# A change to a kernel

A Trainium2 kernel in raw Bass. Each change is traced through the code before it is run; then its result is given, and at the end why.

## The inputs

From the reference program:

~~~python
D_MODEL = 1024
BATCH = 1
SEQ = 512
DEPTH = 1
MIX_WIDTH = D_MODEL
HEAD_DIM = 64
ATT_WIDTH = MIX_WIDTH // 2
ATT_HEADS = ATT_WIDTH // HEAD_DIM
IDX_HEADS = 4
IDX_DIM = HEAD_DIM
TOPK_MAX = 256
Q_BLOCK = 128
ROPE_THETA = 10000.0
INDEXER_SCALE = (IDX_HEADS ** -0.5) * (IDX_DIM ** -0.5)
SSD_WIDTH = MIX_WIDTH - ATT_WIDTH
SSD_HEAD_DIM = 64
SSD_HEADS = SSD_WIDTH // SSD_HEAD_DIM
SSD_GROUPS = 2
D_STATE = 64
CONV_WIDTH = 4
CONV_CH = SSD_WIDTH + 2 * SSD_GROUPS * D_STATE
CHUNK = 128
N_GROUPS_MOE = 4
EXPERTS_PER_GROUP = 4
N_EXPERTS = N_GROUPS_MOE * EXPERTS_PER_GROUP
TOP_K_IN_GROUP = 2
EXPERT_FF = 256
ALPHA = (2 * DEPTH) ** 0.25
BETA = (8 * DEPTH) ** -0.25
LN_EPS = 1e-5
IN_SPLIT_SIZES = (ATT_WIDTH, HEAD_DIM, HEAD_DIM, IDX_HEADS * IDX_DIM, IDX_DIM, IDX_HEADS, SSD_WIDTH, CONV_CH, SSD_HEADS)
IN_WIDTH = sum(IN_SPLIT_SIZES)
IN_SPLIT_POINTS = tuple(int(v) for v in np.cumsum(IN_SPLIT_SIZES)[:-1])
DEPTH_2 = 2
MEM_LEN = 256
RNN_WIDTH = D_MODEL
def setup_inputs(seed=0):
    out = dict(first_inputs(seed))
    for name, value in second_inputs(seed + 1).items():
        if name != "x":
            out[name + "_2"] = value
    return out
def setup_inputs(seed=0):
    import zlib
    import numpy as np
    out = dict(_drawn_inputs(seed))
    spreads = {}
    factors = {'conv_b': 5.777,
     'b_route_group': 18.599,
     'b_route_expert': 8.0,
     'conv_b_2': 6.6,
     'b_rg_2': 200.0,
     'b_ig_2': 64.0,
     'sinks_2': 24.508}
    for name, (base, spread) in spreads.items():
        noise = np.random.default_rng([zlib.crc32(name.encode()), seed]).standard_normal(out[name].shape)
        drawn = base * np.exp(spread * noise) if base else spread * noise
        out[name] = jnp.asarray(drawn.astype(out[name].dtype))
    for name, factor in factors.items():
        out[name] = (out[name] * factor).astype(out[name].dtype)
    return out
~~~

## The kernel

This version passes the check below. Parts that the changes do not touch are left out, as marked.

~~~python
from contextlib import ExitStack
import numpy as np
import concourse.bass as bass
from concourse import mybir
ALU = mybir.AluOpType
ACT = mybir.ActivationFunctionType
F32 = mybir.dt.float32
F32R = mybir.dt.float32r
I32 = mybir.dt.int32
AX = mybir.AxisListType
P = 128
T = 512
NT = T // P
D = 1024
KD = D // P
# ... lines 16 to 21 left out
EXPERTS, GROUPS, FF1 = 16, 4, 256
# ... lines 23 to 27 left out
Q_HEADS2, KV_HEADS2, X_HEADS = 16, 2, 4
FF2 = 2816
# ... lines 30 to 36 stand in the diff
SLABS = L_BASE + LAYERS * N_LAYER
PER_GROUP = EXPERTS // GROUPS
SPILL = 3
BLOCKS = GROUPS + SPILL
# ... lines 41 to 48 stand in the diff
PHASE_SEMS = (
    "params_landed",
# ... lines 51 to 71 left out
    "chunk_products", "state_ready",
    "gate_in", "gate_exp",
# ... lines 74 to 80 stand in the diff
    "r_done", "i_done", "i_used", "tanh_done", "decay_done", "mult2", "mult", "gelu_done",
)
def tables():
# ... lines 84 to 102 left out
    c["cmask"] = np.where(j <= i, 0.0, NEG).astype(np.float32)
    c["cmask_t"] = np.where(j >= i, 0.0, NEG).astype(np.float32)
# ... lines 105 to 110 stand in the diff
    c["cos1"] = np.cos(ang1).T[np.arange(P) % 32].astype(np.float32)
    c["sin1"] = np.sin(ang1).T[np.arange(P) % 32].astype(np.float32)
# ... lines 113 to 117 left out
    return np.ascontiguousarray(np.concatenate([c[n] for n, _ in CONSTS], axis=1))
def build(nc, A, out):
    KB = 1024
    top = [(nc.sbuf_base + 63) // 64 * 64]
    def place(name, shape, dtype=F32, offset=None):
        size = 4 * int(np.prod(shape[1:]))
        if offset is None:
            offset, top[0] = top[0], (top[0] + size + 63) // 64 * 64
# ... lines 126 to 135 stand in the diff
    const = place("const", [P, NCONST])
    gain = place("gain", [P, 2, D])
    gain_f = place("gain_f", [P, 2, KD])
# ... lines 139 to 146 left out
    rdev = place("rdev", [P, NT])
    shift = place("shift", [P, NT])
# ... lines 149 to 155 stand in the diff
    short = place("short", [P, 1])
    sp = place("sp", [P, 8, 32])
# ... lines 158 to 164 left out
    route_b = place("route_b", [P, 20])
    rt = place("rt", [P, NT, 64])
    slots = place("slots", [P, 8])
    slot_no = nc.alloc_sbuf_tensor_at("slot_no", [P, NT], I32, offset=top[0])
    spill_no = nc.alloc_sbuf_tensor_at("spill_no", [P, SPILL], I32, offset=top[0] + 32)
    top[0] += 64
    spill = place("spill", [P, 8, 4])
    arena = top[0]
    consts = {}
    at = 0
    for name, width in CONSTS:
        consts[name] = const[:, at:at + width]
        at += width
    ident = consts["ident"]
    ps = nc.alloc_psum_tensor("ps", [P, 8, 512], F32)
# ... lines 180 to 192 left out
    narrow_f = place("narrow_f", [20, T], F32, 64)
# ... lines 194 to 200 left out
    xsk = place("xsk", [P, NT, 512], F32, 16)
    sq = place("sq", [P, 512], F32, 24)
# ... lines 203 to 224 stand in the diff
    kr = place("kr", [P, T], F32, 16)
    ks = place("ks", [P, 4, T], F32, 40)
# ... lines 227 to 271 left out
    with ExitStack() as ctx:
        def sem(name):
            return ctx.enter_context(nc.semaphore(name))
        s = {name: sem(name) for name in PHASE_SEMS}
# ... lines 276 to 278 left out
        raw_landed = [sem(f"raw_landed{i}") for i in range(RING)]
        hi_done, lo_done, slab_used = sem("hi_done"), sem("lo_done"), sem("slab_used")
        arrived, stored, start, loads_begun = sem("arrived"), sem("stored"), sem("start"), sem("loads_begun")
        first_landed, x_landed = sem("first_landed"), [sem("x_landed0"), sem("x_landed1")]
# ... lines 283 to 289 stand in the diff
            def __init__(self):
                self.n, self.base, self.turns, self.looped = 0, 0, 0, False
# ... lines 292 to 297 left out
        def view(w):
            return w.rearrange("(k p) n -> p k n", p=P)
# ... lines 300 to 306 stand in the diff
            w = view(A["w_in"][0])
            for c0, n in ((Q0, 256), (Q0 + 256, 256), (KV0, 256), (IQ0 + 128, 196)):
                yield from f_pair(w, c0, n)
            for c0 in (XBC0, XBC0 + 256, XBC0 + 512):
                yield from f_pair(w, c0)
# ... lines 312 to 319 stand in the diff
            w = view(A["w_in_2"][l])
            for c0 in [KK0, *range(QQ0, KK0, 256)]:
# ... lines 322 to 336 left out
            for p in range(2):
                yield from f_pair(branch, 256 * p)
# ... lines 339 to 357 stand in the diff
            def load(src):
                slot = slab.n % RING
                if slab.looped or slab.n >= RING:
                    sync.wait_ge(lo_done, slab.at(1 - RING))
                    if slab.looped:
                        sync.sem_inc(loads_begun, 1)
                k, n = src.shape[1], src.shape[2]
                sync.dma_start(w_raw[:, slot, :k * n].rearrange("p (k n) -> p k n", k=k), src)\
                    .then_inc(raw_landed[slot], 16)
                slab.n += 1
            for src in slabs_first():
# ... lines 369 to 380 stand in the diff
                w = A[name][0]
                return w[PER_GROUP * b + j] if b < GROUPS else w[bass.ds(spilled[b - GROUPS] * PER_GROUP + j, 1)][0]
            def load_up(u, half):
                ks_ = slice(4 * half, 4 * half + 4)
# ... lines 385 to 388 left out
                load_pair(pair_of(u, 2), w[:, 0:1, :], w[:, 1:2, :])
            def load_block(b):
# ... lines 391 to 419 stand in the diff
            def low(slot, value):
                pool.wait_ge(hi_done, value)
                pool.tensor_tensor(w_lo[:, slot, :], w_raw[:, slot, :], w_hi[:, slot, :].bitcast(F32),
                                   ALU.subtract).then_inc(lo_done, 1)
# ... lines 424 to 426 left out
                    .then_inc(cleared, 16)
            for n in range(N_FIRST):
# ... lines 429 to 435 stand in the diff
                pool.indirect_dma_start(ysum[:, t, :], None, ys, bass.IndirectOffsetOnAxis(slot_no[:, t:t + 1], 0))\
                    .then_inc(gathered, 16)
# ... lines 438 to 442 left out
        def _(pe):
            slab, phase = Count(), Count()
            used_later = [False]
            def mm(o, a, b, first=True, last=True, inc=None):
                ins = pe.matmul(o, a, b, start=first, stop=last)
                if inc is not None:
                    assert not used_later[0]
                    ins.then_inc(s[inc], 1)
                elif used_later[0]:
                    ins.then_inc(slab_used, 1)
                    used_later[0] = False
                return ins
            def flip(o, a, inc=None):
                n = a.shape[0]
                ins = pe.transpose(o, a, ident[:n, :n])
                if inc is not None:
                    assert not used_later[0]
                    ins.then_inc(s[inc], 1)
                elif used_later[0]:
                    ins.then_inc(slab_used, 1)
                    used_later[0] = False
            def flush():
                if used_later[0]:
                    pe.drain().then_inc(slab_used, 1)
                    used_later[0] = False
# ... lines 468 to 481 left out
            def three_t(o, xh, xl, wh, wl, first, last, inc=None):
                mm(o, xh, wh, first, False)
                mm(o, xh, wl, False, False)
                return mm(o, xl, wh, False, last, inc)
# ... lines 486 to 525 left out
            def narrow(bank, width, follow=False):
                slot = take()
                for k in range(KD):
                    col = k * width
                    if follow:
                        pe.wait_ge(s["lo_ready"], k + 1)
                    three(ps[:, bank, :], w_hi[:, slot, col:col + P], w_lo[:, slot, col:col + P], x_hi[:, k, :],
                          x_lo[:, k, :], k == 0, k == KD - 1, "narrow_products" if k == KD - 1 else None)
                used_later[0] = True
            def narrow_to_tokens(bank, width):
                pe.wait_ge(s["narrow_copied"], 1)
                for t in range(NT):
                    flip(ps[:, bank, t * 32:t * 32 + width], narrow_f[0:width, t * P:t * P + P],
                         "narrow_products" if t == NT - 1 else None)
# ... lines 540 to 675 left out
            to_features(ot1)
# ... lines 677 to 697 stand in the diff
                    pe.wait_ge(s["block_lo"], b + 1)
# ... lines 699 to 710 stand in the diff
                else:
# ... lines 712 to 718 left out
            def down(u):
# ... lines 720 to 723 left out
                pe.wait_ge(s["pair_lo"], n + 1)
                for k in range(2):
                    fk = slice(k * P, k * P + P)
# ... lines 727 to 741 stand in the diff
                    gate_and_up(step, 1)
                    if step % PER_GROUP == 2 and step // PER_GROUP + 1 < BLOCKS:
# ... lines 744 to 749 left out
            with pe.Fori(0, LAYERS) as l:
# ... lines 751 to 760 left out
                def turn(source, evacuated):
                    bank = small_bank()
                    pe.wait_ge(s["evacuated"], evacuated)
# ... lines 764 to 768 left out
                pe.wait_ge(s["evacuated"], 2)
# ... lines 770 to 915 left out
        def _(act):
            slab, phase = Count(), Count()
            links = [0]
            def link(ins):
                links[0] += 1
                ins.then_inc(s["act_link"], 1)
                act.wait_ge(s["act_link"], links[0])
            def barrier():
                act.drain().then_inc(arrived, 1)
                act.wait_ge(go[phase.n % 2], 1)
                act.drain()
                phase.n += 1
                links[0] = 0
            def split(count):
                for _ in range(count):
                    n = slab.n
                    act.wait_ge(raw_landed[n % RING], slab.turns * 16 + 16 * (n // RING + 1))
                    if slab.looped or n >= RING:
                        act.wait_ge(slab_used, slab.at(1 - RING))
                    act.activation(w_hi[:, n % RING, :], w_raw[:, n % RING, :], ACT.Copy).then_inc(hi_done, 1)
                    slab.n += 1
            def load(*pairs):
                for dst, src in pairs:
                    act.dma_start(dst, src).then_inc(s["params_landed"], 16)
            def high_parts(hi, nt=T, affine=None, base=0):
                for k in range(KD):
                    act.wait_ge(s["transposed"], base + k + 1)
                    if affine is None:
# ... lines 944 to 953 stand in the diff
                    act.wait_ge(s["maxima"], u + 1)
                    if u >= 4:
                        act.wait_ge(s["values_read"], u - 3)
                    for h in range(2):
                        act.activation(sc[:, u % 2, h, 0:w], sc[:, u % 2, h, 0:w], ACT.Exp,
                                       bias=nmax[:, u % 4, h:h + 1], accum_out=den[:, u % 4, h:h + 1])\
                           .then_inc(s["probs"], 1)
                exps(0)
                for u, unit in enumerate(units):
# ... lines 963 to 972 left out
                    else:
                        act.wait_ge(s["probs_t"], u + 1)
                        src = ps[:, 4 + u % 2, :].rearrange("p (h n) -> p h n", h=2)
                        act.activation(pt[:, u % 2, :, 0:w], src[:, :, 0:w], ACT.Copy)\
                           .then_inc(s["probs_t_copied"], 1)
            def softplus(e, x, log, u):
                act.wait_ge(s["sp_in"], 1)
                act.activation(e, x, ACT.Exp, scale=-1.0).then_inc(s["sp_exp"], 1)
# ... lines 981 to 987 left out
            def normalise_tiles():
                def normalise(t):
                    act.wait_ge(s["shift_ready"], t + 1)
                    act.activation(res[:, t, :], res[:, t, :], ACT.Identity, scale=rdev[:, t:t + 1],
                                   bias=shift[:, t:t + 1]).then_inc(s["normalised"], 1)
# ... lines 993 to 997 left out
            def norm_high_parts(base=0):
                high_parts(x_hi, affine=lambda k: (gain_f[:, 0, k:k + 1], gain_f[:, 1, k:k + 1]), base=base)
# ... lines 1000 to 1051 left out
            act.wait_ge(s["params_landed"], 16 * 6)
            split(1)
            barrier()
            for c in range(6):
                act.activation(xc1[:, c, :], pf[:, 8 + c, :], ACT.Identity, scale=taps[:, 3, c:c + 1],
                               bias=tap_bias[:, c:c + 1]).then_inc(s["taps0"], 1)
            act.activation(head_in[:, 3, :], head_in[:, 1, :], ACT.Exp).then_inc(s["gate_exp"], 1)
# ... lines 1059 to 1062 left out
            for c in range(4):
                act.wait_ge(s["transposed"], c + 1)
                act.activation(xt1[:, :, c * P:c * P + P], ps[:, c, :].rearrange("p (t n) -> p t n", t=NT),
                               ACT.Copy).then_inc(s["tokens_x"], 1)
# ... lines 1067 to 1069 left out
            act.activation(dec[:, 4, :], dec[:, 0, :], ACT.Exp).then_inc(s["decays"], 1)
            act.activation(dec[:, 5, :], dec[:, 3, :], ACT.Exp).then_inc(s["decays"], 1)
            act.activation(dec_t[:, :], dec[:, 2, :], ACT.Exp).then_inc(s["decays"], 1)
# ... lines 1073 to 1081 left out
            barrier()
            high_parts(oh1, affine=lambda k: (1.0, 0.0) if k < 4 else (norm_w[:, k - 4:k - 3], 0.0))
# ... lines 1084 to 1108 stand in the diff
                    act.wait_ge(s["both_full"], PER_GROUP * (b - 1))
                act.activation(xb_h[:, b % 2, :].rearrange("p (a n) -> p a n", a=2), ps[:, 5:7, :], ACT.Copy)\
                   .then_inc(s["block_hi"], 1)
            def block_store(b):
                act.wait_ge(s["down_done"], PER_GROUP * (b + 1))
                if b:
                    act.wait_ge(block_stored, 16 * b)
                act.activation(yb[:, :].rearrange("p (a n) -> p a n", a=2), ps[:, 2:4, :], ACT.Copy)\
# ... lines 1117 to 1126 stand in the diff
                if u >= 2:
                    act.wait_ge(s["hidden_unit"], u - 1)
                act.activation(esg[:, u % 2, :], ps[:, u % 2, 0:256], ACT.Silu).then_inc(s["silu_unit"], 1)
# ... lines 1130 to 1137 left out
                act.activation(eh[:, u % 2, :], ps[:, 4, 0:256], ACT.Copy).then_inc(s["hidden_h"], 1)
                if step + 1 < UNITS:
                    pair_high(pair_of(step + 1, 0))
                    pair_high(pair_of(step + 1, 1))
# ... lines 1142 to 1148 stand in the diff
                slab.enter(l * N_LAYER, l * (N_LAYER // RING))
                end = slab.n + N_LAYER
# ... lines 1151 to 1158 left out
                act.wait_ge(s["params_landed"], 16 * 6)
                softplus(lam[:, 2, :], lam[:, 1, :], lam[:, 4, :], lam[:, 3, :])
                for j in range(10):
                    act.wait_ge(s["products"], NT + j + 1)
                    dst = qf[:, j - 2, :] if j >= 2 else (kr[:, :] if j == 0 else vr[:, :])
                    act.activation(dst, ps[:, (j % 6), :], ACT.Copy).then_inc(s["evacuated"], 1)
                    if j % 2:
                        split(2)
                for x in range(len(UNITS2) + 4):
                    if x < len(UNITS2):
                        w = width2(UNITS2[x])
                        act.wait_ge(s["maxima"], x + 1)
                        for h in range(2):
                            act.activation(sc2[:, x % 4, h, 0:w + 1], sc2[:, x % 4, h, 0:w + 1], ACT.Exp,
                                           bias=nmax[:, x % 4, h:h + 1], accum_out=den[:, x % 4, h:h + 1])\
                               .then_inc(s["probs"], 1)
                    u = x - 1
                    if 0 <= u < len(UNITS2):
                        w = width2(UNITS2[u])
                        act.wait_ge(s["sums_inverted"], u + 1)
                        act.activation(sc2[:, u % 4, 1, 0:w], sc2[:, u % 4, 1, 0:w], ACT.Copy,
                                       scale=rden[:, u % 4, 1:2]).then_inc(s["divided_too"], 1)
                    u = x - 2
                    if 0 <= u < len(UNITS2):
# ... lines 1183 to 1186 left out
                        src = ps[:, 4 + u % 2, :].rearrange("p (h n) -> p h n", h=2)
# ... lines 1188 to 1321 left out
                act.wait_ge(s["params_landed"], 16 * 8)
# ... lines 1323 to 1327 left out
        def _(dve):
            phase = Count()
            links = [0]
            def link(ins):
                links[0] += 1
                ins.then_inc(s["dve_link"], 1)
                dve.wait_ge(s["dve_link"], links[0])
            def barrier():
                dve.wait_ge(arrived, 2)
                dve.drain()
# ... lines 1338 to 1340 left out
                dve.drain().then_inc(go[phase.n % 2], 1)
                phase.n += 1
                links[0] = 0
            def low_parts(hi, lo, source, nt=T, base=0):
                for k in range(KD):
                    dve.wait_ge(s["hi_ready"], base + k + 1)
                    dve.tensor_tensor(lo[:, k, 0:nt], source(k), hi[:, k, 0:nt].bitcast(F32), ALU.subtract)\
# ... lines 1348 to 1355 stand in the diff
                return v.unsqueeze(2).broadcast_to([v.shape[0], v.shape[1], n])
            def attention(units, width, sc, mask_of, scale, out_of, by_head=False):
                def front(u):
# ... lines 1359 to 1363 left out
                    dst, src = sc[:, u % 2, :, 0:w], ps[:, 2 * (u % 2):2 * (u % 2) + 2, 0:w]
                    mask = mask_of(unit)
                    if mask is None:
                        dve.tensor_scalar(dst, src, scale, None, ALU.mult).then_inc(s["scores_read"], 1)
# ... lines 1368 to 1371 left out
                    dve.tensor_reduce(high, dst, AX.X, ALU.max, negate=True).then_inc(s["maxima"], 1)
# ... lines 1373 to 1473 left out
                link(dve.tensor_tensor(ix[:, i - 1, w - P:w], ix[:, i - 1, w - P:w], consts["cmask"], ALU.add))
            link(dve.tensor_copy(mb[:, 0, 0:P], consts["cmask"]))
# ... lines 1476 to 1535 left out
            for c in range(NT):
# ... lines 1537 to 1551 left out
                for g in range(S_GROUPS):
                    ins = dve.tensor_tensor(heads(yt[:, 256 * g:256 * g + 256], 4), heads(ps[:, 5 + 2 * g, 0:256], 4),
# ... lines 1554 to 1564 left out
            dve.wait_ge(s["deviation"], 1)
            link(dve.reciprocal(rdev[:, :], dev[:, :]))
# ... lines 1567 to 1585 stand in the diff
                link(dve.tensor_reduce(best, logits, AX.X, ALU.max))
                link(dve.tensor_tensor(onehot, logits, one4(best, 4), ALU.is_equal))
# ... lines 1588 to 1595 left out
            dve.tensor_tensor(g_exp, g_log, one4(g_max, 4), ALU.subtract).then_inc(s["gate_in"], 1)
# ... lines 1597 to 1601 left out
            dve.tensor_tensor(total, before[:, NT - 1, :], g_hot[:, NT - 1, :], ALU.add).then_inc(s["group_hot"], 1)
            dve.wait_ge(s["counted"], 1)
            upto, of_group, spare = spill[:, 0, :], spill[:, 1, :], spill[:, 2, :]
            place_no, tmp4 = slots[:, 0:4], rt[:, :, 40:44]
# ... lines 1606 to 1620 left out
            link(dve.tensor_tensor(slots[:, 4:8], slots[:, 4:8], over, ALU.mult))
            link(dve.tensor_tensor(place_no, place_no, slots[:, 4:8], ALU.add))
# ... lines 1623 to 1633 stand in the diff
                link(dve.tensor_tensor(e_tmp, rt[:, :, 4 + 4 * g:8 + 4 * g], one4(rt[:, :, 28 + g:29 + g], 4), ALU.mult))
                link(dve.tensor_tensor(e_log, e_log, e_tmp, ALU.add))
            m1, m2, hot1, hot2, e12 = rt[:, :, 21:22], rt[:, :, 22:23], rt[:, :, 40:44], rt[:, :, 44:48], rt[:, :, 52:53]
            first_of_best(e_log, m1, hot1)
            link(dve.tensor_scalar(e_tmp, hot1, NEG, None, ALU.mult))
# ... lines 1639 to 1644 stand in the diff
            link(dve.tensor_scalar(w1, e12, 1.0, None, ALU.add))
            link(dve.tensor_tensor(w1, w1, gsum, ALU.mult))
            link(dve.reciprocal(w1, w1))
# ... lines 1648 to 1670 stand in the diff
                dve.wait_ge(s["silu_unit"], u + 1)
# ... lines 1672 to 1679 left out
                dve.tensor_tensor(el[:, u % 2, :], ps[:, 4, 0:256], eh[:, u % 2, :].bitcast(F32), ALU.subtract)\
                   .then_inc(s["hidden_l"], 1)
# ... lines 1682 to 1687 stand in the diff
                dve.scalar_tensor_tensor(res[:, t, :], res[:, t, :], ALPHA1, ysum[:, t, :], ALU.mult, ALU.add)\
                   .then_inc(s["summed"], 1)
# ... lines 1690 to 1696 stand in the diff
                softplus_end(lam[:, 0, :], lam[:, 2, :], lam[:, 3, :], lam[:, 4, :], lam[:, 5, :], lam[:, 6, :])
# ... lines 1698 to 1700 left out
                def turn(n, raw, dst):
# ... lines 1702 to 1706 left out
                    dve.tensor_tensor(dst, vbuf[:, 0, :], vbuf[:, 1, :], ALU.add).then_inc(s["turned"], 1)
# ... lines 1708 to 1770 left out
                for j in range(8):
                    dve.wait_ge(s["taps0"], j + 1)
                    for back in (1, 2, 3):
                        ins = dve.scalar_tensor_tensor(xc2[:, j, back:T], t4[:, j % 4, 0:T - back],
# ... lines 1775 to 1791 left out
                def low(j):
                    dve.wait_ge(s["hi_ready"], 8 + j + 1)
# ... lines 1794 to 1805 left out
                for p in range(4):
                    b = 4 * (p % 2)
                    for c in range(2):
                        j = 2 * p + c
                        dve.wait_ge(s["evacuated"], j + 1)
# ... lines 1811 to 1814 left out
                        dve.tensor_tensor(mg[:, j, :], mg[:, j, :], vbuf[:, c, :], ALU.add).then_inc(s["chunk_ready"], 1)
                    for j in (2 * p, 2 * p + 1):
                        dve.wait_ge(s["hi_ready"], j + 1)
# ... lines 1818 to 1824 stand in the diff
                attention(UNITS3, width3, sc3, lambda unit: None, 256 ** -0.5,
# ... lines 1826 to 1832 stand in the diff
                    for p in range(n // 2):
# ... lines 1834 to 1858 left out
            dve.wait_ge(s["normalised"], NT)
            residual_gain()
            dve.drain().then_inc(finished, 1)
# ... lines 1862 to 1887 left out
~~~

## The check

Each version is built for the chip and then run in the instruction-level simulator with its race detector on. The run must end, and the outputs must be finite and agree with the reference within bounds. A version can fail by a data race, a semaphore race, a deadlock, NaN or inf, wrong values, a read of memory that it has not written, or a refusal by the build. The simulator fills memory that was never written with NaN and refuses most reads of bytes that still belong to an earlier tile.

## Change 1, to the kernel above

~~~diff
--- before.py
+++ after.py
@@ -30,7 +30,7 @@
 XR0, GR0, QQ0, KK0, VV0, GRNN0, GATT0 = 0, 1024, 2048, 3072, 3200, 3328, 4352
 SLAB, RING = 1024, 3
 TAIL = 2
-N_FIRST = 28
+N_FIRST = 27
 N_LAYER = 168
 FF_HALVES = ((0, 12), (12, 10))
 L_BASE = N_FIRST
@@ -41,8 +41,9 @@
 UNITS = BLOCKS * PER_GROUP
 ROW = D + PER_GROUP
 PAIR = 2 * SLAB
+RAWS, SPLITS = 6, 4
 CONSTS = [("ident", 128), ("rot1", 128), ("dup", 128), ("duprot", 128), ("rot2", 128), ("swap", 128),
-          ("tri", 128), ("cmask", 128), ("cmask_t", 128), ("swamask", 256), ("one", 128),
+          ("tri", 128), ("cmask", 128), ("cmask_t", 128), ("swamask", 256), ("one", 128), ("count", 128),
           ("cos1", T), ("sin1", T), ("cos2", T), ("sin2", T)]
 NCONST = sum(n for _, n in CONSTS)
 LAYER_BARRIERS = 6
@@ -74,7 +75,7 @@
     "gates_full", "ups_full",
     "silu_done", "hidden", "hidden_hi", "hidden_lo",
     "first_half_summed",
-    "group_hot", "counted", "slots_ready",
+    "group_hot", "counted", "chosen", "slots_ready", "first_gates", "first_gates_copied",
     "pair_hi", "pair_lo", "pair_used",
     "both_full", "silu_unit", "hidden_unit", "hidden_turned", "hidden_h", "hidden_l", "down_done",
     "block_turned", "block_hi", "block_lo", "block_out",
@@ -105,6 +106,7 @@
     w = np.arange(2 * P)[None, :]
     c["swamask"] = np.where((w > i) & (w <= i + P), 0.0, NEG).astype(np.float32)
     c["one"] = np.ones((P, P), np.float32)
+    c["count"] = np.broadcast_to(j, (P, P)).astype(np.float32)
     pos = np.arange(T, dtype=np.float32)
     inv1 = np.float32(10000.0) ** (-np.arange(0, HD, 2, dtype=np.float32) / np.float32(HD))
     ang1 = (pos[:, None] * inv1[None, :]).astype(np.float32)
@@ -126,10 +128,12 @@
         else:
             offset = arena + int(offset * KB)
         return nc.alloc_sbuf_tensor_at(name, shape, dtype, offset=offset)
+    ring_at = top[0]
     w_raw = place("w_raw", [P, RING, SLAB])
     w_hi = place("w_hi", [P, RING, SLAB], F32R)
     w_lo = place("w_lo", [P, RING, SLAB], F32R)
-    res = place("res", [P, NT, D])
+    rows = place("rows", [P, NT, ROW])
+    res = rows[:, :, 0:D]
     x_at = top[0]
     x_hi = place("x_hi", [P, KD, T], F32R)
     x_lo = place("x_lo", [P, KD, T], F32R)
@@ -149,7 +153,6 @@
     nmax = place("nmax", [P, 4, 2])
     den = place("den", [P, 4, 2])
     rden = place("rden", [P, 4, 2])
-    vbuf_at = top[0]
     vbuf = place("vbuf", [P, 2, T])
     iw = place("iw", [P, NT, I_HEADS])
     top8 = place("top8", [P, 8])
@@ -203,22 +206,23 @@
     xdec = place("xdec", [P, NT, 512], F32, 38)
     oh1 = place("oh1", [P, KD, T], F32R, 0)
     ol1 = place("ol1", [P, KD, T], F32R, 16)
-    pair_raw = place("pair_raw", [P, RING, PAIR], F32, 0)
-    pair_h = place("pair_h", [P, RING, PAIR], F32R, 24)
-    pair_l = place("pair_l", [P, RING, PAIR], F32R, 48)
-    xblk = place("xblk", [P, 2, ROW], F32, 72)
-    esg = place("esg", [P, 2, 256], F32, 80.5)
-    ehd = place("ehd", [P, 2, 256], F32, 82.5)
-    eh = place("eh", [P, 2, 256], F32R, 84.5)
-    el = place("el", [P, 2, 256], F32R, 86.5)
-    yb = place("yb", [P, D], F32, 88.5)
-    early = x_at - arena
-    xrow = place("xrow", [P, NT, ROW], F32, early / KB)
-    ysum = place("ysum", [P, NT, D], F32, early / KB)
-    xb_h = place("xb_h", [P, 2, D], F32R, early / KB + 16.125)
-    xb_l0 = place("xb_l0", [P, D], F32R, early / KB + 24.125)
-    xb_l1 = place("xb_l1", [P, D], F32R, (vbuf_at - arena) / KB)
-    xb_l = (xb_l0, xb_l1)
+    below = (ring_at - arena) / KB
+    pair_raw = [place(f"pair_raw{i}", [P, PAIR], F32, 8 * i if i < 2 else below + 8 * (i - 2)) for i in range(RAWS)]
+    pair_h = place("pair_h", [P, SPLITS, PAIR], F32R, 16)
+    pair_l = place("pair_l", [P, SPLITS, PAIR], F32R, 48)
+    yb = place("yb", [P, D], F32, 80)
+    sel = place("sel", [P, NT, P], F32, 84)
+    route_w = place("route_w", [P, KD, 20], F32, 86)
+    early = (x_at - arena) / KB
+    xt = place("xt", [P, KD, T], F32, early)
+    xblk = place("xblk", [P, 2, ROW], F32, early)
+    esg = place("esg", [P, 2, 256], F32, early + 8.0625)
+    ehd = place("ehd", [P, 2, 256], F32, early + 10.0625)
+    eh = place("eh", [P, 2, 256], F32R, early + 12.0625)
+    el = place("el", [P, 2, 256], F32R, 87)
+    ysum = place("ysum", [P, NT, D], F32, early)
+    xb_h = place("xb_h", [P, 2, D], F32R, early + 16)
+    xb_l = place("xb_l", [P, 2, D], F32R, early + 24)
     xs = nc.dram_tensor("xs", (BLOCKS * P, ROW), F32, kind="Internal").ap()
     ys = nc.dram_tensor("ys", (BLOCKS * P, D), F32, kind="Internal").ap()
     qf = place("qf", [P, 8, T], F32, 0)
@@ -283,7 +287,8 @@
         go = [sem("go_even"), sem("go_odd")]
         finished = sem("finished")
         blanked, cleared, scattered, block_stored, gathered = sem("blanked"), sem("cleared"), sem("scattered"), sem("block_stored"), sem("gathered")
-        pair_landed = [sem(f"pair_landed{i}") for i in range(RING)]
+        pair_landed = [sem(f"pair_landed{i}") for i in range(RAWS)]
+        pairs_read = sem("pairs_read")
         block_landed = [sem("block_landed0"), sem("block_landed1")]
         block = ctx.enter_context(nc.Block())
         class Count:
@@ -300,7 +305,7 @@
         def f_pair(v, c0, width=256):
             for h in range(2):
                 yield v[:, 4 * h:4 * h + 4, c0:c0 + width]
-        def rows(v, ks_, c0=0):
+        def rows_of(v, ks_, c0=0):
             for k in ks_:
                 yield v[:, k:k + 1, c0:c0 + D]
         def slabs_first():
@@ -312,8 +317,7 @@
             yield w[:, :, DT0:DT0 + 8]
             for h in range(4):
                 yield w[:, 2 * h:2 * h + 2, Z0:Z0 + 512]
-            yield from rows(view(A["w_out"][0]), range(KD))
-            yield view(A["w_route"][0])
+            yield from rows_of(view(A["w_out"][0]), range(KD))
         def pair_of(u, part):
             return (3 * u - 1 + part if u else part) if part < 2 else 3 * u + 4 - (u == UNITS - 1) * 2
         def layer_slabs(l):
@@ -339,19 +343,19 @@
             for p in range(2, 4):
                 yield from f_pair(w, gate + 256 * p)
                 yield from f_pair(branch, 256 * p)
-            yield from rows(view(A["w_out_2"][l]), range(KD))
+            yield from rows_of(view(A["w_out_2"][l]), range(KD))
             for p in range(4):
                 yield from f_pair(view(A["cq_w_2"][l]), 256 * p)
             for p in range(4):
                 yield from f_pair(view(A["ckv_w_2"][l]), 256 * p)
-            yield from rows(view(A["ckv_w_2"][l]), range(KD), D)
-            yield from rows(view(A["co_w_2"][l]), range(KD))
+            yield from rows_of(view(A["ckv_w_2"][l]), range(KD), D)
+            yield from rows_of(view(A["co_w_2"][l]), range(KD))
             wi, wo = view(A["ffn_wi_2"][l]), view(A["ffn_wo_2"][l])
             for c0, n in FF_HALVES:
                 for p in range(n // 2):
                     yield from f_pair(wi, 128 * c0 + 256 * p)
                     yield from f_pair(wi, FF2 + 128 * c0 + 256 * p)
-                yield from rows(wo, range(c0, c0 + n))
+                yield from rows_of(wo, range(c0, c0 + n))
         @block.sync
         def _(sync):
             slab = Count()
@@ -369,12 +373,12 @@
                 load(src)
             assert slab.n == N_FIRST
             def load_pair(n, *halves):
-                if n >= RING:
-                    sync.wait_ge(s["pair_lo"], n - RING + 1)
+                if n >= RAWS:
+                    sync.wait_ge(s["pair_lo"], n - RAWS + 1)
                 for i, src in enumerate(halves):
                     k = src.shape[1]
-                    sync.dma_start(pair_raw[:, n % RING, i * SLAB:i * SLAB + SLAB].rearrange("p (k n) -> p k n", k=k), src)\
-                        .then_inc(pair_landed[n % RING], 16)
+                    sync.dma_start(pair_raw[n % RAWS][:, i * SLAB:i * SLAB + SLAB].rearrange("p (k n) -> p k n", k=k), src)\
+                        .then_inc(pair_landed[n % RAWS], 16)
             spilled = []
             def weights_of(name, u):
                 b, j = u // PER_GROUP, u % PER_GROUP
@@ -391,29 +395,31 @@
                 if b >= 2:
                     sync.wait_ge(s["hidden_unit"], PER_GROUP * (b - 1))
                 sync.dma_start(xblk[:, b % 2, :], xs[b * P:b * P + P, :]).then_inc(block_landed[b % 2], 16)
-            sync.wait_ge(slab_used, N_FIRST - 1)
+            sync.wait_ge(slab_used, N_FIRST)
             load_up(0, 0)
             load_up(0, 1)
             load_up(1, 0)
-            sync.wait_ge(scattered, 16 * NT)
-            load_block(0)
-            for b in range(SPILL):
-                spilled.append(sync.value_load(spill_no[0:1, b:b + 1], min_val=0, max_val=GROUPS - 1))
             load_up(1, 1)
             for u in range(UNITS):
                 load_down(u)
+                if u == 0:
+                    sync.wait_ge(scattered, 16 * NT)
+                    for b in range(SPILL):
+                        spilled.append(sync.value_load(spill_no[0:1, b:b + 1], min_val=0, max_val=GROUPS - 1))
+                    load_block(1)
                 if u + 2 < UNITS:
                     load_up(u + 2, 0)
                     load_up(u + 2, 1)
-                if u % PER_GROUP == 1 and u // PER_GROUP + 1 < BLOCKS:
+                if u % PER_GROUP == 1 and 2 <= u // PER_GROUP + 1 < BLOCKS:
                     load_block(u // PER_GROUP + 1)
+            sync.wait_ge(pairs_read, 1)
             with sync.Fori(0, LAYERS) as l:
                 slab.enter(l * N_LAYER)
                 for src in layer_slabs(l):
                     load(src)
             assert slab.n == L_BASE + N_LAYER, slab.n
             sync.wait_ge(finished, 1)
-            sync.dma_start(out[0].rearrange("(t p) d -> p t d", p=P), res[:, :, :]).then_inc(stored, 16)
+            sync.dma_start(out[0].rearrange("(t p) d -> p t d", p=P), res).then_inc(stored, 16)
             sync.wait_ge(stored, 16)
         @block.gpsimd
         def _(pool):
@@ -429,7 +435,7 @@
                 low(n % RING, n + 1)
             pool.wait_ge(s["slots_ready"], 1)
             for t in range(NT):
-                pool.indirect_dma_start(xs, bass.IndirectOffsetOnAxis(slot_no[:, t:t + 1], 0), xrow[:, t, :], None)\
+                pool.indirect_dma_start(xs, bass.IndirectOffsetOnAxis(slot_no[:, t:t + 1], 0), rows[:, t, :], None)\
                     .then_inc(scattered, 16)
             pool.wait_ge(block_stored, 16 * BLOCKS)
             for t in range(NT):
@@ -677,21 +683,37 @@
             barrier()
             rows_t(oh1, ol1, KD)
             normed_to_features()
-            narrow(0, 20, follow=True)
-            flush()
-            narrow_to_tokens(7, 20)
+            pe.wait_ge(s["hi_ready"], NT)
+            for k in range(KD):
+                pe.wait_ge(s["hi_ready"], k + 1)
+                for t in range(NT):
+                    mm(ps[:, t, 0:20], xt[:, k, t * P:t * P + P], route_w[:, k, :], k == 0, k == KD - 1,
+                       "narrow_products" if k == KD - 1 and t == NT - 1 else None)
             pe.wait_ge(s["group_hot"], 1)
             hot, before, total = (rt[:, :, c:c + 4] for c in (28, 32, 36))
             mm(ps[:, 6, 0:16], consts["tri"], hot, True, False)
             mm(ps[:, 6, 0:16], consts["one"], before, False, True)
             mm(ps[:, 6, 16:20], consts["one"], total[:, 0, :], inc="counted")
+            def of_chunk(row, k):
+                return row.rearrange("q (p k) -> q k p", k=KD)[:, k, :]
+            def block_bank(k):
+                return ps[:, 5 + k // 4, (k % 4) * P:(k % 4) * P + P]
+            def choose_first():
+                pe.wait_ge(s["chosen"], 1)
+                for k in range(KD):
+                    for t in range(NT):
+                        mm(block_bank(k), of_chunk(res[:, t, :], k), sel[:, t, :], t == 0, t == NT - 1,
+                           "block_turned" if k == KD - 1 and t == NT - 1 else None)
+            def choose_first_gates():
+                pe.wait_ge(s["slots_ready"], 1)
+                for t in range(NT):
+                    mm(ps[:, 7, 0:PER_GROUP], sel[:, t, :], rows[:, t, D:ROW], t == 0, t == NT - 1,
+                       "first_gates" if t == NT - 1 else None)
             def turn_block(b):
-                pe.wait_ge(block_landed[b % 2], 16 * (b // 2 + 1))
-                if b:
-                    pe.wait_ge(s["block_lo"], b)
+                pe.wait_ge(block_landed[b % 2], 16 * ((b - 1) // 2 + 1 if b % 2 else b // 2))
+                pe.wait_ge(s["block_lo"], b)
                 for k in range(KD):
-                    flip(ps[:, 5 + k // 4, (k % 4) * P:(k % 4) * P + P], xblk[:, b % 2, k * P:k * P + P],
-                         "block_turned" if k == KD - 1 else None)
+                    flip(block_bank(k), of_chunk(xblk[:, b % 2, 0:D], k), "block_turned" if k == KD - 1 else None)
             def gate_and_up(u, half):
                 b, n = u // PER_GROUP, pair_of(u, half)
                 if half == 0:
@@ -699,12 +721,12 @@
                     if u >= 2:
                         pe.wait_ge(s["hidden_unit"], u - 1)
                 pe.wait_ge(s["pair_lo"], n + 1)
-                wh, wl = (w[:, n % RING, :].rearrange("p (g k n) -> p k g n", g=2, k=4) for w in (pair_h, pair_l))
+                wh, wl = (w[:, n % SPLITS, :].rearrange("p (g k n) -> p k g n", g=2, k=4) for w in (pair_h, pair_l))
                 for kk in range(4):
                     k = 4 * half + kk
                     xk = slice(k * P, k * P + P)
                     o = ps[:, u % 2, :].rearrange("p (g n) -> p g n", g=2)
-                    ins = three_t(o, xb_h[:, b % 2, xk], xb_l[b % 2][:, xk], wh[:, kk], wl[:, kk], k == 0, k == 7,
+                    ins = three_t(o, xb_h[:, b % 2, xk], xb_l[:, b % 2, xk], wh[:, kk], wl[:, kk], k == 0, k == 7,
                                   "both_full" if k == 7 else None)
                 if half == 0:
                     ins.then_inc(s["pair_used"], 1)
@@ -727,15 +749,17 @@
                     for half in range(2):
                         wk = slice(k * SLAB + 512 * half, k * SLAB + 512 * half + 512)
                         final = k == 1 and half == 1
-                        ins = three_t(ps[:, 2 + half, :], eh[:, u % 2, fk], el[:, u % 2, fk], pair_h[:, n % RING, wk],
-                                      pair_l[:, n % RING, wk], j == 0 and k == 0, j == PER_GROUP - 1 and k == 1,
+                        ins = three_t(ps[:, 2 + half, :], eh[:, u % 2, fk], el[:, u % 2, fk], pair_h[:, n % SPLITS, wk],
+                                      pair_l[:, n % SPLITS, wk], j == 0 and k == 0, j == PER_GROUP - 1 and k == 1,
                                       "down_done" if final else None)
             def free_pair():
                 pe.drain().then_inc(s["pair_used"], 1)
-            turn_block(0)
+            choose_first()
             for step in range(UNITS + 1):
                 if step < UNITS:
                     gate_and_up(step, 0)
+                if step == 0:
+                    choose_first_gates()
                 if step:
                     turn_hidden(step - 1)
                 if step < UNITS:
@@ -944,10 +968,8 @@
                         act.activation(hi[:, k, 0:nt], ps[:, k, 0:nt], ACT.Copy).then_inc(s["hi_ready"], 1)
                         continue
                     g, b = affine(k)
-                    if k >= 2:
-                        act.wait_ge(s["lo_ready"], base + k - 1)
-                    link(act.activation(vbuf[:, k % 2, 0:nt], ps[:, k, 0:nt], ACT.Identity, scale=g, bias=b))
-                    act.activation(hi[:, k, 0:nt], vbuf[:, k % 2, 0:nt], ACT.Copy).then_inc(s["hi_ready"], 1)
+                    link(act.activation(ps[:, k, 0:nt], ps[:, k, 0:nt], ACT.Identity, scale=g, bias=b))
+                    act.activation(hi[:, k, 0:nt], ps[:, k, 0:nt], ACT.Copy).then_inc(s["hi_ready"], 1)
             def attention(units, width, sc, pt, by_head=False):
                 def exps(u):
                     w = width(units[u])
@@ -1084,25 +1106,19 @@
             barrier()
             act.wait_ge(cleared, 16 * BLOCKS)
             load_norm("ln1_g", "ln1_b", 0)
-            load((route_b[:, :], A["b_route"][0].partition_broadcast(P)))
-            split(KD - TAIL)
+            load((route_b[:, :], A["b_route"][0].partition_broadcast(P)), (route_w[:, :, :], view(A["w_route"][0])))
+            split(N_FIRST - slab.n)
             normalise_tiles()
-            act.wait_ge(s["params_landed"], 16 * 5)
-            norm_high_parts()
-            act.wait_ge(s["narrow_products"], 1)
-            act.activation(narrow_f[:, :], ps[0:20, 0, :], ACT.Copy).then_inc(s["narrow_copied"], 1)
-            act.wait_ge(s["narrow_products"], 2)
-            act.activation(rt[:, :, 0:20], ps[:, 7, 0:P].rearrange("p (t n) -> p t n", t=NT)[:, :, 0:20], ACT.Copy)\
-               .then_inc(s["evacuated"], 1)
-            act.wait_ge(s["gate_in"], 1)
-            act.activation(rt[:, :, 24:28], rt[:, :, 24:28], ACT.Exp).then_inc(s["gate_exp"], 1)
-            act.wait_ge(s["gate_in"], 2)
-            act.activation(rt[:, :, 52:53], rt[:, :, 52:53], ACT.Exp).then_inc(s["gate_exp"], 1)
+            act.wait_ge(s["params_landed"], 16 * 6)
+            for k in range(KD):
+                act.wait_ge(s["transposed"], k + 1)
+                act.activation(xt[:, k, :], ps[:, k, :], ACT.Identity, scale=gain_f[:, 0, k:k + 1],
+                               bias=gain_f[:, 1, k:k + 1]).then_inc(s["hi_ready"], 1)
             def pair_high(n):
-                act.wait_ge(pair_landed[n % RING], 32 * (n // RING + 1))
-                if n >= RING:
-                    act.wait_ge(s["pair_used"], n - RING + 1)
-                act.activation(pair_h[:, n % RING, :], pair_raw[:, n % RING, :], ACT.Copy).then_inc(s["pair_hi"], 1)
+                act.wait_ge(pair_landed[n % RAWS], 32 * (n // RAWS + 1))
+                if n >= SPLITS:
+                    act.wait_ge(s["pair_used"], n - SPLITS + 1)
+                act.activation(pair_h[:, n % SPLITS, :], pair_raw[n % RAWS][:, :], ACT.Copy).then_inc(s["pair_hi"], 1)
             def block_high(b):
                 act.wait_ge(s["block_turned"], b + 1)
                 if b >= 2:
@@ -1117,10 +1133,17 @@
                    .then_inc(s["block_out"], 1)
                 act.wait_ge(s["block_out"], b + 1)
                 act.dma_start(ys[b * P:b * P + P, :], yb[:, :]).then_inc(block_stored, 16)
-            for n in range(RING):
-                pair_high(n)
+            pair_high(0)
             block_high(0)
-            pair_high(RING)
+            pair_high(1)
+            pair_high(2)
+            act.wait_ge(s["gate_in"], 1)
+            act.activation(rt[:, :, 24:28], rt[:, :, 24:28], ACT.Exp).then_inc(s["gate_exp"], 1)
+            act.wait_ge(s["gate_in"], 2)
+            act.activation(rt[:, :, 52:53], rt[:, :, 52:53], ACT.Exp).then_inc(s["gate_exp"], 1)
+            pair_high(3)
+            act.wait_ge(s["first_gates"], 1)
+            act.activation(xblk[:, 0, D:ROW], ps[:, 7, 0:PER_GROUP], ACT.Copy).then_inc(s["first_gates_copied"], 1)
             for step in range(1, UNITS + 1):
                 u = step - 1
                 act.wait_ge(s["both_full"], u + 1)
@@ -1142,7 +1165,7 @@
             block_store(BLOCKS - 1)
             assert slab.n == L_BASE, slab.n
             load_norm("ln2_g", "ln2_b", 0)
-            act.wait_ge(s["params_landed"], 16 * 9)
+            act.wait_ge(s["params_landed"], 16 * 10)
             barrier()
             normalise_tiles()
             with act.Fori(0, LAYERS) as l:
@@ -1348,8 +1371,6 @@
                        .then_inc(s["lo_ready"], 1)
             def from_banks(nt=T):
                 return lambda k: ps[:, k, 0:nt]
-            def from_vbuf(k):
-                return vbuf[:, k % 2, :]
             def heads(v, n):
                 return v.rearrange("p (h n) -> p h n", h=n)
             def wide(v, n):
@@ -1567,19 +1588,19 @@
             for c in range(NT):
                 dve.tensor_scalar(ot1[:, c, 512:D], ot1[:, c, 512:D], rdev[:, c:c + 1], None, ALU.mult)
             barrier()
-            low_parts(oh1, ol1, from_vbuf)
+            low_parts(oh1, ol1, from_banks())
             barrier()
             layer_norm(ALPHA1)
-            low_parts(x_hi, x_lo, from_vbuf)
-            dve.wait_ge(s["normalised"], NT)
+            dve.wait_ge(s["transposed"], KD)
+            dve.wait_ge(s["hi_ready"], 1)
             for t in range(NT):
                 ins = dve.tensor_tensor(res[:, t, :], res[:, t, :], gain[:, 0, :], ALU.mult)
             link(ins)
             for t in range(NT):
                 ins = dve.tensor_tensor(res[:, t, :], res[:, t, :], gain[:, 1, :], ALU.add)
             link(ins)
-            dve.wait_ge(s["evacuated"], 1)
-            link(dve.tensor_tensor(rt[:, :, 0:20], rt[:, :, 0:20],
+            dve.wait_ge(s["narrow_products"], 1)
+            link(dve.tensor_tensor(rt[:, :, 0:20], ps[:, 0:NT, 0:20],
                                    route_b[:, :].unsqueeze(1).broadcast_to([P, NT, 20]), ALU.add))
             one4 = lambda v, n: v.broadcast_to([P, NT, n])
             def first_of_best(logits, best, onehot):
@@ -1623,11 +1644,21 @@
             link(dve.scalar_tensor_tensor(place_no, rt[:, :, 60], -float(P), place_no, ALU.mult, ALU.add))
             link(dve.tensor_scalar(place_no, place_no, 4.0 * P - 1.0, None, ALU.add))
             link(dve.tensor_copy(slot_no[:, :], place_no))
-            for j in range(SPILL):
-                link(dve.tensor_scalar(spill[:, 6, :], upto, j + 0.5, None, ALU.is_lt))
-                link(dve.tensor_reduce(spill[:, 7, j:j + 1], spill[:, 6, :], AX.X, ALU.add))
-            link(dve.tensor_scalar(spill[:, 7, 0:SPILL], spill[:, 7, 0:SPILL], float(GROUPS - 1), None, ALU.min))
-            link(dve.tensor_copy(spill_no[:, :], spill[:, 7, 0:SPILL]))
+            for t in range(NT):
+                ins = dve.tensor_scalar(sel[:, t, :], consts["count"], place_no[:, t:t + 1], None, ALU.is_equal)
+            ins.then_inc(s["chosen"], 1)
+            def pair_low(n):
+                dve.wait_ge(s["pair_hi"], n + 1)
+                dve.tensor_tensor(pair_l[:, n % SPLITS, :], pair_raw[n % RAWS][:, :], pair_h[:, n % SPLITS, :].bitcast(F32),
+                                  ALU.subtract).then_inc(s["pair_lo"], 1)
+            def block_low(b):
+                dve.wait_ge(s["block_hi"], b + 1)
+                dve.tensor_tensor(xb_l[:, b % 2, :].rearrange("p (a n) -> p a n", a=2), ps[:, 5:7, :],
+                                  xb_h[:, b % 2, :].bitcast(F32).rearrange("p (a n) -> p a n", a=2), ALU.subtract)\
+                   .then_inc(s["block_lo"], 1)
+            pair_low(0)
+            block_low(0)
+            pair_low(1)
             e_log, e_tmp = rt[:, :, 32:36], rt[:, :, 36:40]
             link(dve.tensor_tensor(e_log, rt[:, :, 4:8], one4(rt[:, :, 28:29], 4), ALU.mult))
             for g in range(1, GROUPS):
@@ -1639,6 +1670,11 @@
             link(dve.tensor_tensor(e_tmp, e_tmp, e_log, ALU.add))
             first_of_best(e_tmp, m2, hot2)
             dve.tensor_tensor(e12, m2, m1, ALU.subtract).then_inc(s["gate_in"], 1)
+            for j in range(SPILL):
+                link(dve.tensor_scalar(spill[:, 6, :], upto, j + 0.5, None, ALU.is_lt))
+                link(dve.tensor_reduce(spill[:, 7, j:j + 1], spill[:, 6, :], AX.X, ALU.add))
+            link(dve.tensor_scalar(spill[:, 7, 0:SPILL], spill[:, 7, 0:SPILL], float(GROUPS - 1), None, ALU.min))
+            link(dve.tensor_copy(spill_no[:, :], spill[:, 7, 0:SPILL]))
             dve.wait_ge(s["gate_exp"], 2)
             gsum, w1, w2 = rt[:, :, 53:54], rt[:, :, 54:55], rt[:, :, 55:56]
             link(dve.tensor_reduce(gsum, g_exp, AX.X, ALU.add))
@@ -1648,23 +1684,10 @@
             link(dve.tensor_tensor(w2, w1, e12, ALU.mult))
             link(dve.tensor_tensor(hot1, hot1, one4(w1, 4), ALU.mult))
             link(dve.tensor_tensor(hot2, hot2, one4(w2, 4), ALU.mult))
-            for t in range(NT):
-                dve.tensor_copy(xrow[:, t, 0:D].rearrange("q (k p) -> q p k", k=KD),
-                                res[:, t, :].rearrange("q (p k) -> q p k", k=KD))
-            dve.tensor_tensor(xrow[:, :, D:ROW], hot1, hot2, ALU.add).then_inc(s["slots_ready"], 1)
-            def pair_low(n):
-                dve.wait_ge(s["pair_hi"], n + 1)
-                dve.tensor_tensor(pair_l[:, n % RING, :], pair_raw[:, n % RING, :], pair_h[:, n % RING, :].bitcast(F32),
-                                  ALU.subtract).then_inc(s["pair_lo"], 1)
-            def block_low(b):
-                dve.wait_ge(s["block_hi"], b + 1)
-                dve.tensor_tensor(xb_l[b % 2][:, :].rearrange("p (a n) -> p a n", a=2), ps[:, 5:7, :],
-                                  xb_h[:, b % 2, :].bitcast(F32).rearrange("p (a n) -> p a n", a=2), ALU.subtract)\
-                   .then_inc(s["block_lo"], 1)
-            for n in range(RING):
-                pair_low(n)
-            block_low(0)
-            pair_low(RING)
+            dve.tensor_tensor(rows[:, :, D:ROW], hot1, hot2, ALU.add).then_inc(s["slots_ready"], 1)
+            pair_low(2)
+            pair_low(3)
+            dve.wait_ge(s["first_gates_copied"], 1)
             for step in range(1, UNITS + 1):
                 u = step - 1
                 b, j = u // PER_GROUP, u % PER_GROUP
@@ -1682,6 +1705,7 @@
                 if step + 1 < UNITS:
                     pair_low(pair_of(step + 1, 0))
                     pair_low(pair_of(step + 1, 1))
+            dve.drain().then_inc(pairs_read, 1)
             barrier()
             def add_experts(t):
                 dve.wait_ge(gathered, 16 * NT)
@@ -1690,7 +1714,7 @@
             layer_norm(1.0, in_banks=False, add=add_experts)
             norm_links = links[0]
             with dve.Fori(0, LAYERS) as l:
-                low_parts(x_hi, x_lo, from_vbuf)
+                low_parts(x_hi, x_lo, from_banks())
                 dve.wait_ge(s["params_landed"], 16 * 6)
                 link(dve.tensor_scalar(lam[:, 0, :], lam[:, 0, :], -1.0, None, ALU.mult))
                 softplus_start(lam[:, 0, :], lam[:, 1, :])
@@ -1818,7 +1842,7 @@
                         dve.tensor_tensor(ml[:, j, :], mg[:, j, :], mh[:, j, :].bitcast(F32), ALU.subtract)
                 barrier()
                 layer_norm(ALPHA2)
-                low_parts(x_hi, x_lo, from_vbuf)
+                low_parts(x_hi, x_lo, from_banks())
                 residual_gain()
                 low_parts(mem_h, mem_l, from_banks(MEM), nt=MEM, base=KD)
                 barrier()
@@ -1826,7 +1850,7 @@
                           lambda unit: heads(ot3[:, unit[0], 512 * unit[1]:512 * unit[1] + 512], 2))
                 low_parts(oh3, ol3, from_banks())
                 layer_norm(ALPHA2)
-                low_parts(x_hi, x_lo, from_vbuf, base=KD)
+                low_parts(x_hi, x_lo, from_banks(), base=KD)
                 residual_gain()
                 pairs = 0
                 for half, (c0, n) in enumerate(FF_HALVES):
~~~

### Trace

1. Hunks in order.
- `N_FIRST` 28 to 27. `RAWS, SPLITS = 6, 4`. New constant `count`. New semaphores `chosen`, `first_gates`, `first_gates_copied`, `pairs_read`.
- `rows` [P, NT, 1028] holds `res` as a view. `pair_raw` becomes six buffers, two at the arena start and four over the slab ring. `pair_h` and `pair_l` get four slots. `xblk`, `esg`, `ehd`, `eh`, `xb_h` and `xb_l` move to the x area, and `xt` is new there. `sel` and `route_w` are new.
- Sync: wait on 27 slabs, no load of block 0, spill values read after the first down load.
- Pool: scatter from `rows`.
- PE: routing by plain fp32 matmuls into banks 0-3. Block 0 is chosen by matmul with `sel` into banks 5-6, its gates into bank 7.
- ACT: affine in place in PSUM, new routing copy, `RAWS`/`SPLITS` indices, reordered exps.
- DVE: low parts from banks, `sel`, early pair and block lows, moved spill code, `pairs_read`.

2. Layout. From `ring_at` the ring is 3 x 12 KiB = 36 KiB. `pair_raw[2..5]` take `below + 0..32`, inside it. In the arena: `pair_raw[0,1]` 0-16, `pair_h` 16-48, `pair_l` 48-80, `yb` 80-84, `sel` 84-86, `route_w` 86-86.625, `el` 87-89. Nothing overlaps. In the x area `xblk` takes 2*1028*4 = 8224 bytes and `esg` starts at 8256. `ehd` is at 10.0625 and `eh` ends at 14.0625. `xb_h` is 16-24 and `xb_l` 24-32, the end of `x_lo`. The persistent growth is 64 + 512 bytes. The hidden placements prevent a total.

3. Ring reuse on the way in. Could pair 2 land on `w_raw` while a slab is live? Sync waits `slab_used` for 27. The last slab's increment rides on a PE instruction after its last use, and ACT and Pool finished that slab before PE took it. All four ring buffers and `oh1` are then free. `route_w` no longer needs a slab, so 27 is the full count. `split(N_FIRST - slab.n)` is 5, where the old call made 6 and ended at 28.

4. Ring reuse on the way out. `load(src)` in the layer loop writes `w_raw` over `pair_raw[2]` and part of `[3]`. Sync waits `pairs_read`, from `dve.drain()` after the last `pair_low`. Each `pair_low` waits `pair_hi`, so the ACT reads are over too. ACT writes `w_hi` after `raw_landed` and Pool writes `w_lo` after `hi_done`, both behind that wait. Closed.

5. Pair counters. Loads go 0, 1, 2, 3, then down(0) = 4, then 5, 6, 7. Pair 6 reuses raw slot 0 and waits `pair_lo` 1. Pair 4 reuses split slot 0 and waits `pair_used` 1, given by `gate_and_up(0, 0)`. The last pair is 3*27+4-2 = 83, raw slot 5, waiting `pair_lo` 78. Each raw load adds 32 and ACT waits 32*(n//6+1). Consistent.

6. Is there a cycle at the start? DVE sends `chosen` without ACT's exps as far as printed. PE chooses block 0. ACT does pair 0, block 0, pairs 1 and 2, then both exps. DVE does low 0, block low 0, low 1, then `gate_in` 2, waits `gate_exp` 2 and sends `slots_ready`. PE runs `gate_and_up(0, 0)` with `pair_lo` 1 and `block_lo` 1, then waits `slots_ready`. ACT's pair 3 needs only its DMA. Sync has issued pairs 0-4 before waiting `scattered`. No wait leads back.

7. Routing. `params_landed` rises from 5 to 6 for the extra DMA, and the later 9 becomes 10. PE waits `hi_ready` 4 before writing banks 0-3, so ACT has finished with them, and then `k+1`. ACT meanwhile is in banks 4-7. Each bank `t` holds one group started at k = 0, so interleaving four groups clears no other group's bits. DVE reads `ps[:, 0:NT, 0:20]` after `narrow_products`, a single PSUM operand in fp32. `group_hot` comes later, so bank 6 is written after `hi_ready` 8.

8. Gain applied to `res`. Might DVE overwrite rows that PE still transposes? `transposed` at KD covers every transpose, and `hi_ready` 1 lies behind ACT's parameter wait. Closed.

9. Selecting block 0. `count[p, j]` is j, as `cmask` compares a column index `j` with `i`. `sel[q, t, j]` is 1 where token q's slot is j, so slots of 128 and above give zero rows. `of_chunk(row, k)` takes features p*8+k, exactly what the old permuted copy put in chunk k. The output is [feature, slot], as the transpose gave. Each group of four is finished before the next group in the same bank starts. The Trainium skill's PSUM page says `first_mm` clears bits and not data, so the finished columns stay. Blocks 1 to 6 use `of_chunk` on unpermuted rows from `xs`, which now come unpermuted from `rows`. Both sides changed together.

10. Gates. `rows[:, :, D:ROW]` is written by DVE before `slots_ready`; PE and Pool read it after that. Bank 7 goes to `xblk[:, 0, D:ROW]` by ACT, and DVE waits `first_gates_copied`. Block 2's DMA into that half waits `hidden_unit` 4, after all block 0 gate reads. `block_landed`: b = 1 waits 16, b = 2 waits 16, b = 3 waits 32, b = 6 waits 48. With block 0 never loaded, these equal the loads issued.

11. Moved buffers over `xt`. ACT writes the gates and `esg` after PE finished routing. Block 1's DMA follows `scattered`. `ysum` covers `xblk` to `eh`; Pool gathers after `block_stored` 112, behind the last `down_done`, which is behind every hidden unit and PE read. `spill_no` is finished before `slots_ready`, and sync reads it after `scattered`.

12. In-place affine: ACT writes bank k, links, copies to `hi`, and DVE then subtracts from the same bank. ACT is by then on bank k+1, so the two do not meet. The link orders the read after the write, and fp32 PSUM writes by ACT are legal. Removing the `lo_ready` wait goes with `vbuf` no longer being the buffer.

13. Does PE overwrite a bank before DVE's subtraction? Formerly `hi_ready` freed the bank; now `lo_ready` must. For `oh1` a barrier follows. The first-layer routing no longer makes low parts. In the second-layer phases products need `x_lo` and so some `lo_ready`. With `base` 0, a product following k in bank 0 is safe after `lo_ready` 1. The memory transposes, whose low parts are read from the banks with `base=KD`, and the banks of the other first products stand in omitted lines. This is the one place where an unchanged wait could be too weak, and nothing printed shows that it is.

14. Weighing. Counts, slots, lifetimes and the chunk order close. The riskiest new access is DVE's read of bank k in `low_parts(x_hi, x_lo, from_banks())`. On the ACT side `hi_ready` closes it; on the PE side only `lo_ready`, which the products need for `x_lo`, does. A PSUM race there is the main residual risk, then an omitted use of `res` that a strided view would not allow. The forecast is a pass.

Verdict before the run: it passes the check (chance of passing: 66 in 100).

### Result

The version passed the check. It also gave the right result on a Trainium2 chip.

## Why change 1 passed

A near version failed with a data race:

~~~text
RaceCondition: Single-core race (core 0)
READ(const_55) without proper synchronization with prior op WRITE(xb_l_134) which is DVE instruction #475, but this READ is only synchronized with DVE instructions through #473.
Prior Instruction I-14273 : DVE TensorTensor wait:S[block_hi]>=2 out=[dt.float32r@xb_l_134_set+1024:[[2048, 128], [1, 1024]]] in=[dt.float32@ps_set+2560:[[4096, 128], [1, 1024]], dt.float32@xb_h_133_set+1024:[[2048, 128], [1, 1024]]] op=AluOpType.subtract  update:S[block_lo]++1
[cut]
~~~

From that version to this one:

~~~diff
--- before.py
+++ after.py
@@ -220,8 +220,8 @@
     ehd = place("ehd", [P, 2, 256], F32, early + 10.0625)
     eh = place("eh", [P, 2, 256], F32R, early + 12.0625)
-    el = place("el", [P, 2, 256], F32R, early + 14.0625)
+    el = place("el", [P, 2, 256], F32R, 87)
     ysum = place("ysum", [P, NT, D], F32, early)
-    xb_h = place("xb_h", [P, 2, D], F32R, early + 16.125)
-    xb_l = place("xb_l", [P, 2, D], F32R, early + 24.125)
+    xb_h = place("xb_h", [P, 2, D], F32R, early + 16)
+    xb_l = place("xb_l", [P, 2, D], F32R, early + 24)
     xs = nc.dram_tensor("xs", (BLOCKS * P, ROW), F32, kind="Internal").ap()
     ys = nc.dram_tensor("ys", (BLOCKS * P, D), F32, kind="Internal").ap()
~~~

The easiest place to break is the end of the x area. `x_hi` and `x_lo` are each 8*512*4 bytes = 16 KiB, so `x_lo` ends at `early` + 32 KiB. `const = place("const", [P, NCONST])` starts there, with `ident` as its first columns. `xb_l` is 2*1024*4 = 8 KiB. `place("xb_l", [P, 2, D], F32R, early + 24)` ends exactly at that border.

In the near version `el` ended at 14.0625 + 2 = 16.0625 KiB, which pushed `xb_h` to 16.125 and `xb_l` to 24.125. Slot 1 of `xb_l` then ran to 32.125 KiB, 128 bytes into `const`: the first 32 columns of `ident`. The message fits this. The write is `block_low(1)`: it waits `block_hi` >= 2 and writes at +1024 elements for 1024. The racing read is of `const`, likely a PE transpose through `ident[:n, :n]`; the cut message does not name the reader.

Moving `el` to 87 in the arena lets `xb_h` sit at 16 and `xb_l` at 24. At 87 it clears `route_w`, which ends at 86.625. The deciding rule comes from the code: `place` with an explicit offset reserves nothing and checks no neighbour.

The trace in hindsight. The forecast was right. Step 2 decided it: it placed `xb_l` at "24-32, the end of x_lo", the very border that the near version crossed, though it did not name `const` as what lies beyond.

Step 3 is false in "All four ring buffers": the slab ring has three, `w_raw`, `w_hi` and `w_lo`; the four are the `pair_raw` buffers laid over them. Its statement on the last slab's increment also rested on omitted PE lines. Step 1 is loose in listing `xb_h` and `xb_l` among the buffers that move to the x area: `xb_h` and `xb_l0` were already there, at 16.125 and 24.125, and only the second half of `xb_l` came from the `vbuf` place.

Step 13 left open whether PE could refill a bank before DVE's subtraction, because the lines were left out. The simulator found no such race, and the chip run gave the right result. Step 14 ranked that doubt highest, while the near failure lay in the layout.

To carry over. When a change overlays buffers at hand-computed offsets on a reserved area, add each buffer's size to its offset and compare the end with the area's end. Name the tensor placed next, since even 128 bytes too many can reach a constant.
